# A change to a kernel

A Trainium2 kernel in raw Bass. Each change is traced through the code before it is run; then its result is given, and at the end why.

## The inputs

From the reference program:

~~~python
D_MODEL = 1024
BATCH = 1
SEQ = 256
DEPTH = 1
CHUNK = 64
N_LEFT_CHUNKS = 8
BAND = (N_LEFT_CHUNKS + 1) * CHUNK
ATT_HEADS = 8
HEAD_DIM = 64
ATT_WIDTH = ATT_HEADS * HEAD_DIM
MAX_REL = 128
SGU_BLOCK = 128
SGU_GROUPS = 8
SGU_WIDTH = 512
SGU_GROUP_DIM = SGU_WIDTH // SGU_GROUPS
IN_WIDTH = 3 * ATT_WIDTH + 2 * SGU_WIDTH
N_BRANCHES = 2
N_EXPERTS = 32
TOP_K = 4
D_EXPERT = D_MODEL
SWIGLU_LIMIT = 7.0
SWIGLU_ALPHA = 1.702
EXPERT_BLOCK = 256
N_MOD = 6
EPS = 1e-6
kernel_name = "hybrid_chunk_attn_gmlp_moe_block"
_drawn_inputs = setup_inputs
def setup_inputs(seed: int = 0) -> dict:
    key = jax.random.key(seed)
    ks = jax.random.split(key, 26)
    L, D = DEPTH, D_MODEL
    def nrm(k, shape, scale):
        return jax.random.normal(k, shape, jnp.float32) * scale
    return {
        "x": nrm(ks[0], (BATCH, SEQ, D), 1.0),
        "c": nrm(ks[1], (BATCH, D), 1.0),
        "w_ada": nrm(ks[2], (L, D, N_MOD * D), D ** -0.5),
        "b_ada": nrm(ks[3], (L, N_MOD * D), 0.02),
        "g_pre_mix": 1.0 + nrm(ks[4], (L, D), 0.05),
        "g_post_mix": 1.0 + nrm(ks[5], (L, D), 0.05),
        "w_in": nrm(ks[6], (L, D, IN_WIDTH), D ** -0.5),
        "rel_bias": nrm(ks[7], (L, ATT_HEADS, 2 * MAX_REL + 1), 0.5),
        "sgu_ln_g": 1.0 + nrm(ks[8], (L, SGU_WIDTH), 0.05),
        "sgu_ln_b": nrm(ks[9], (L, SGU_WIDTH), 0.02),
        "w_spatial": nrm(ks[10], (L, SGU_GROUPS, SGU_BLOCK, SGU_BLOCK), 0.5 * SGU_BLOCK ** -0.5),
        "b_spatial": 1.0 + nrm(ks[11], (L, SGU_GROUPS, SGU_BLOCK), 0.1),
        "w_branch_a": nrm(ks[12], (L, ATT_WIDTH, D), ATT_WIDTH ** -0.5),
        "w_branch_b": nrm(ks[13], (L, SGU_WIDTH, D), SGU_WIDTH ** -0.5),
        "w_gate": nrm(ks[14], (L, D, N_BRANCHES * D), D ** -0.5),
        "b_gate": nrm(ks[15], (L, N_BRANCHES * D), 0.02),
        "w_out": nrm(ks[16], (L, D, D), D ** -0.5),
        "g_pre_ffn": 1.0 + nrm(ks[17], (L, D), 0.05),
        "g_post_ffn": 1.0 + nrm(ks[18], (L, D), 0.05),
        "w_router": nrm(ks[19], (L, D, N_EXPERTS), D ** -0.5),
        "b_router": nrm(ks[20], (L, N_EXPERTS), 0.01),
        "w_gate_up": nrm(ks[21], (L, N_EXPERTS, D, 2 * D_EXPERT), D ** -0.5),
        "b_gate_up": nrm(ks[22], (L, N_EXPERTS, 2 * D_EXPERT), 0.02),
        "w_down": nrm(ks[23], (L, N_EXPERTS, D_EXPERT, D), D_EXPERT ** -0.5),
        "b_down": nrm(ks[24], (L, N_EXPERTS, D), 0.02),
    }
def setup_inputs(seed=0):
    import zlib
    import numpy as np
    out = dict(_drawn_inputs(seed))
    spreads = {}
    factors = {'b_gate': 4.127, 'b_gate_up': 6.096, 'b_down': 8.0, 'sgu_ln_g': 3.2, 'sgu_ln_b': 3.494}
    for name, (base, spread) in spreads.items():
        noise = np.random.default_rng([zlib.crc32(name.encode()), seed]).standard_normal(out[name].shape)
        drawn = base * np.exp(spread * noise) if base else spread * noise
        out[name] = __import__('jax').numpy.asarray(drawn.astype(out[name].dtype))
    for name, factor in factors.items():
        out[name] = (out[name] * factor).astype(out[name].dtype)
    return out
~~~

## The kernel

This version passes the check below. Parts that the changes do not touch are left out, as marked.

~~~python
from contextlib import ExitStack
import concourse.bass as bass
from concourse import mybir
ALU = mybir.AluOpType
ACT = mybir.ActivationFunctionType
F32 = mybir.dt.float32
I32 = mybir.dt.int32
BF16 = mybir.dt.bfloat16
AX = mybir.AxisListType
P = 128
TOK, D = 256, 1024
TT = TOK // P
KD = D // P
AW = 512
KA = AW // P
HEADS, HD = 8, 64
NREL = 257
GROUPS = 8
NMOD = 6
NEXP, TOPK = 32, 4
F = 1024
# ... lines 22 to 28 stand in the diff
TAKEN, FILLER = -3e38, 3e38
RANK, COUNT = 2 * NEXP, 4 * NEXP
BW = 3 * P
PAGE = 4096
PAIR = 2 * P
RING = 5
PAGES = [("dve", "ada", 1, 0), ("dve", "ada", 1, 1), ("pe", "q", 0, 0), ("dve", "ada", 0, 0), ("dve", "ada", 0, 1)]
# ... lines 36 to 44 left out
def bias_rows_of(slot, hh):
    return slice(64 * slot + 32 * hh, 64 * slot + 32 * hh + NBR)
def page_of(name, part=0, half=0):
    return [n for n, pg in enumerate(PAGES) if pg[1:] == (name, part, half)][0]
def consumed(n):
    who, name, i, _ = PAGES[n]
# ... lines 51 to 58 left out
def block_program(nc, x, c, w_ada, b_ada, g_pre_mix, g_post_mix, w_in, rel_rev, sgu_ln_g, sgu_ln_b,
                  w_spatial, b_spatial, w_branch_a, w_branch_b, w_gate, b_gate, w_out, g_pre_ffn,
                  g_post_ffn, w_router, b_router, w_gate_up, b_gate_up, w_down, b_down, out):
    with ExitStack() as ctx:
        def sb(name, shape, dt=F32):
            return ctx.enter_context(nc.sbuf_tensor(name, shape, dt))
# ... lines 65 to 68 left out
        arena = sb("arena", [P, 11 * PAGE])
        def page(n, cols=PAGE):
            return arena[:, n * PAGE:n * PAGE + cols]
        def part(start, cols):
            return arena[:, start:start + cols]
        at5 = 5 * PAGE
        x_hat = part(at5, TT * D).rearrange("p (t d) -> p t d", t=TT)
# ... lines 76 to 87 left out
        x_sb = part(at8, TT * D).rearrange("p (t d) -> p t d", t=TT)
# ... lines 89 to 91 left out
        shift = part(at8 + 8192, D)
        scale = part(at8 + 9216, D)
        gain1 = part(at8 + 10240, D)
        yaT = part(at8 + 11264, KA * TOK).rearrange("p (m t) -> p m t", m=KA)
        x1T = part(at8 + 11264, KD * P).rearrange("p (k t) -> p k t", k=KD)
        x_squares = part(at8 + 6144, D)
        c_rows = part(at8 + 5120, P)[0:KD, :]
        col_rows = part(at8 + 5248, P)[0:3 * KD, :]
        mod_rows = part(at8 + 5376, P)[0:2 * KD, :]
        gu_w = [part(b * 4 * PAGE, 4 * PAGE).rearrange("p (k s f) -> p k s f", k=KD, s=2) for b in range(2)]
        dlo_w = [page(9 - b).rearrange("p (k d) -> p k d", k=4) for b in range(2)]
        dhi_w = page(10).rearrange("p (k d) -> p k d", k=4)
        x1_back = page(0, TT * D).rearrange("p (t d) -> p t d", t=TT)
# ... lines 105 to 111 stand in the diff
        rank = sb("rank", [P, TT, NEXP])
# ... lines 113 to 120 stand in the diff
        pick = sb("pick", [96 + NBR, NBR, TB])
        work = sb("work", [P, 3200])
        prob = work[:, 0:2 * BW].rearrange("p (b k) -> p b k", b=2)
        probT = work[:, 768:768 + 2 * BW]
        ln_g = work[:, 1152:1152 + AW]
        ln_b = work[:, 1664:1664 + AW]
        wr = work[:, 2176:2176 + KD * NEXP].rearrange("p (k e) -> p k e", k=KD)
        before = work[:, 2432:2432 + P]
# ... lines 129 to 136 left out
        hgT = work[:, 384:896]
        actT = work[:, 2176:2688]
# ... lines 139 to 141 left out
        glu = work[:, 1664:2176].rearrange("p (h n) -> p h n", h=2)
        lin = work[:, 2176:2688].rearrange("p (h n) -> p h n", h=2)
        sig = work[:, 2688:3200].rearrange("p (h n) -> p h n", h=2)
        chosen = work[:, 0:64].rearrange("p (t e) -> p t e", t=TT)
        expo = work[:, 64:128].rearrange("p (t e) -> p t e", t=TT)
        over = work[:, 128:384].rearrange("p (e m) -> p e m", m=8)
        nblk_f = work[:, 384:448].rearrange("p (w e) -> p w e", w=2)
        small = sb("small", [P, 352])
# ... lines 150 to 175 left out
        UP, TOKS, TURN = (0, 1), 2, 3
        pp = psum("pp", [P, 4, 512])
        po = psum("po", [P, 4, 512])
        bias_rows = nc.dram_tensor("bias_rows", [HEADS, BW], F32)
        gain2_dram = nc.dram_tensor("gain2_dram", [1, D], F32)
        x1_dram = nc.dram_tensor("x1_dram", [P, TT, D], F32)
# ... lines 182 to 188 left out
        s_gain = [sem(f"s_gain{i}") for i in range(4)]
        s_gspill, s_places, s_gback = sem("s_gspill"), sem("s_places"), sem("s_gback")
# ... lines 191 to 193 left out
        s_adasum, s_mod_a, s_mod_v = sem("s_adasum"), sem("s_mod_a"), sem("s_mod_v")
# ... lines 195 to 216 left out
        s_dlo = [sem(f"s_dlo{b}") for b in range(2)]
        s_dhi = [sem(f"s_dhi{r}") for r in range(2)]
# ... lines 219 to 223 left out
        s_gu, s_glu, s_lin, s_sig = sem("s_gu"), sem("s_glu"), sem("s_lin"), sem("s_sig")
        s_tmp, s_actv, s_aT, s_aTev = sem("s_tmp"), sem("s_actv"), sem("s_aT"), sem("s_aTev")
        s_y, s_ysb = sem("s_y"), sem("s_ysb")
        s_fin, s_sqf, s_uf, s_ssf = sem("s_fin"), sem("s_sqf"), sem("s_uf"), sem("s_ssf")
        s_x1b, s_yo, s_out = sem("s_x1b"), sem("s_yo"), sem("s_out")
        ada_v = w_ada[0].rearrange("(k p) n -> p k n", p=P)
        in_v = w_in[0].rearrange("(k p) n -> p k n", p=P)
        gate_v = w_gate[0].rearrange("(k p) n -> p k n", p=P)
        ba_v = w_branch_a[0].rearrange("(k p) n -> p k n", p=P)
# ... lines 233 to 239 stand in the diff
        def page_src(n):
            _, name, i, half = PAGES[n]
            if name == "ada":
                return ada_v[:, 4 * half:4 * half + 4, i * D:(i + 1) * D]
# ... lines 244 to 250 left out
        def page_k(n, k):
            cols = D if PAGES[n][1] in ("ada", "wo", "ba", "bb") else AW
            return page(n % RING)[:, k * cols:(k + 1) * cols]
        def page_landed(eng, n):
            eng.wait_ge(s_page[n % RING], 16 * (n // RING + 1))
        def page_free(eng, n):
            signal, count = consumed(n)
            eng.wait_ge({"dve_page": s_dve_page, "branch": s_br, "wo": s_wo, "proj": s_proj}[signal], count)
        def branch_bank(m):
# ... lines 260 to 265 stand in the diff
            def small_loads(n):
                if n == 0:
                    sp.dma_start(c_rows, c.rearrange("a (k p) -> (a k) p", p=P)).then_inc(s_c, 16)
                    sp.dma_start(brow[:, P - 1:BW], rel_rev[0]).then_inc(s_brow, 16)
# ... lines 270 to 273 left out
                if n == 8:
                    sp.dma_start(gain1, g_post_mix[0:1, :].to_broadcast([P, D])).then_inc(s_gain[1], 16)
                if n == 10:
                    sp.dma_start(ln_g, sgu_ln_g[0:1, :].to_broadcast([P, AW])).then_inc(s_ln, 16)
                    sp.dma_start(ln_b, sgu_ln_b[0:1, :].to_broadcast([P, AW])).then_inc(s_ln, 16)
                    for r in range(2):
                        sp.dma_start(bsb[HD * r:HD * r + HD, :, :],
# ... lines 281 to 287 stand in the diff
            def load_bgu(slot, e):
                for hh in range(2):
                    sp.dma_start(bgu[bias_rows_of(slot, hh), :, :], bgu_v[e]).then_inc(s_bgu[slot], 16)
            def load_gu(slot, e, i):
                sp.dma_start(gu_w[slot][:, 2 * i:2 * i + 2, :, :].rearrange("p k s f -> p (k s f)"),
                             gu_v[e, :, i, :]).then_inc(s_gup[slot][i], 16)
            for n in range(len(PAGES)):
# ... lines 295 to 298 left out
                if n == page_of("wo", 0):
                    sp.wait_ge(s_zero, 2)
                    for j in range(2):
                        sp.dma_start(y_sb[j * TB:j * TB + NEXP, :],
# ... lines 303 to 308 left out
                if n == page_of("ada", 1, 1):
                    sp.dma_start(page(n)[:, 0:2 * D].rearrange("p (k n) -> p k n", k=2),
                                 src[:, 0:2, :]).then_inc(s_split, 16)
                    sp.dma_start(page(n)[:, 2 * D:4 * D].rearrange("p (k n) -> p k n", k=2),
                                 src[:, 2:4, :]).then_inc(s_page[n], 16)
                    continue
                if n == page_of("q"):
                    for half, signal in enumerate((s_qsplit, s_page[n])):
                        cols = slice(half * TOK, (half + 1) * TOK)
                        sp.dma_start(page(n).rearrange("p (k n) -> p k n", k=KD)[:, :, cols],
                                     src[:, :, cols]).then_inc(signal, 16)
                    continue
# ... lines 321 to 333 stand in the diff
            load_gu(1, 1, 2)
# ... lines 335 to 340 stand in the diff
            load_gu(0, 0, 3)
            page_free(sp, page_of("wo", 1))
            load_gu(1, 1, 0)
            sp.wait_ge(s_spill, 16 * TT)
# ... lines 345 to 362 left out
            with sp.Fori(0, NEXP // 2 - 1) as i:
                for slot in range(2):
# ... lines 365 to 367 left out
                    e = sp.value_load(expert_i[0:1, bass.ds(i * 2 + (2 + slot), 1)], min_val=0, max_val=NEXP - 1)
                    load_gu(slot, e, 0)
                    sp.wait_ge(s_gfree, total * 3 + 1)
                    load_gu(slot, e, 1)
# ... lines 372 to 376 left out
                    load_bgu(slot, e)
                    for q in range(2, 4):
                        load_gu(slot, e, q)
                    load_dlo(slot, e)
                    count_blocks(i * 2 + (1 + slot))
            total = sp.snap(done, min_val=1, max_val=NEXP * NBLK)
            last_e = sp.snap(dhi_expert, min_val=0, max_val=NEXP - 1)
            sp.wait_ge(s_dhi_free, total)
            load_dhi(last_e, 0)
# ... lines 386 to 392 stand in the diff
                    cols = slice(half * 512, half * 512 + 512)
                    sp.dma_start(out_v[:, t, cols], y_out[:, t, cols]).then_inc(s_out, 16)
            sp.wait_ge(s_out, 32 * TT)
        @block.gpsimd
        def _(pool):
            g = nc.gpsimd
            g.memset(ident[:], 0.0).then_inc(s_pool, 1)
# ... lines 400 to 402 left out
            g.affine_select(out=ident[:], in_=ident[:], compare_op=ALU.not_equal, fill=1.0, base=0,
# ... lines 404 to 409 left out
            for group in range(4):
                pool.wait_ge(s_const, 3 + group)
                rows = bias_rows_of(group // 2, group % 2)
                g.tensor_copy(pick[rows, :, :], ident[rows, rows].rearrange("r (i a) -> r i a", a=1).to_broadcast(
                    [NBR, NBR, TB])).then_inc(s_const, 1)
            pool.wait_ge(s_brow, 16)
            g.tensor_copy(brow[:, 0:P - 1], brow[:, P - 1:P].to_broadcast([HEADS, P - 1])).then_inc(s_bfill, 1)
# ... lines 417 to 430 left out
            for t in range(TT):
                pool.wait_ge(s_lnn, t + 1)
                pool.wait_ge(s_ln, 32)
                g.tensor_tensor(vv[:, t, :], vv[:, t, :], ln_g, ALU.mult).then_inc(s_lng, 1)
                pool.wait_ge(s_lng, t + 1)
                g.tensor_tensor(vv[:, t, :], vv[:, t, :], ln_b, ALU.add).then_inc(s_lnd, 1)
            pool.wait_ge(s_mod_v, 3)
            pool.dma_start(gain2_dram[:, :], gain2[0:1, :]).then_inc(s_gspill, 16)
# ... lines 439 to 442 left out
            pool.wait_ge(s_gspill, 16)
# ... lines 444 to 456 left out
            for t in range(TT):
                for half in range(2):
                    cols = slice(half * 512, half * 512 + 512)
                    pool.wait_ge(s_x1, 2 * t + half + 1)
                    g.tensor_tensor(h_sb[:, t, cols], x_sb[:, t, cols], scale[:, cols], ALU.mult).then_inc(s_hm, 1)
                for half in range(2):
                    cols = slice(half * 512, half * 512 + 512)
                    pool.wait_ge(s_hr, 2 * t + half + 1)
                    g.tensor_tensor(h_sb[:, t, cols], h_sb[:, t, cols], shift[:, cols], ALU.add).then_inc(s_h2, 1)
        @block.scalar
        def _(act):
            a = nc.scalar
            for n, rows in enumerate((b_gate[:, 0:D], b_gate[:, D:2 * D], g_pre_mix)):
                act.dma_start(col_rows[n * KD:(n + 1) * KD, :],
                              rows.rearrange("a (k p) -> (a k) p", p=P)).then_inc(s_colrows, 16)
            act.dma_start(mod_rows, b_ada[:, 0:2 * D].rearrange("a (k p) -> (a k) p", p=P)).then_inc(s_modrows, 16)
            act.wait_ge(s_cact, 1)
            a.activation(c_sig, c_col, ACT.Sigmoid).then_inc(s_csig, 1)
            for half in range(2):
                act.dma_start(bm[half], b_ada.rearrange("a (n h d) -> h (a n) d", h=2, d=512)[half]).then_inc(s_bm, 16)
# ... lines 477 to 482 left out
            a.activation(rms[:, 0:2], ssq[:, 0:2], ACT.Sqrt, scale=1.0 / D, bias=eps_col).then_inc(s_ssx, 1)
            act.wait_ge(s_xr, 1)
            for t in range(TT):
                a.activation(x_hat[:, t, :], x_sb[:, t, :], ACT.Copy, scale=rstd[:, t:t + 1]).then_inc(s_xhat, 1)
# ... lines 487 to 494 left out
            for k in (0, 1, 2, 3, 6, 7):
                act.wait_ge(s_mixcol, 1 if k < KD // 2 else 2)
                a.activation(hT[:, k, :], xT_bank(k), ACT.Copy, scale=mix_scale[:, k:k + 1]).then_inc(s_hTa, 1)
# ... lines 498 to 510 left out
            a.activation(q_col, pp[:, bank % 4, 0:KA], ACT.Copy, scale=float(HD) ** -0.5).then_inc(s_projev, 1)
# ... lines 512 to 517 left out
            a.copy(shift, po[:, 0:2, :].rearrange("p b n -> p (b n)")).then_inc(s_mod_a, 1)
# ... lines 519 to 538 left out
            for p in range(KA):
# ... lines 540 to 543 left out
                a.copy(probT[:, 0:4 * P], po[:, 2, :])
                a.copy(probT[:, 4 * P:6 * P], po[:, 3, 2 * P:4 * P]).then_inc(s_pTev, 1)
# ... lines 546 to 549 left out
            for t in range(TT):
                for half in range(2):
                    act.wait_ge(s_wo, 1 if t == 0 else 2 + half)
                    a.activation(squares[half], po[:, 2 * t + half, :], ACT.Square,
                                 scale=float(D) ** -0.5,
# ... lines 555 to 559 left out
                for half in range(2):
                    act.wait_ge(s_x1, 2 * t + half + 1)
                    cols = slice(half * 512, half * 512 + 512)
                    a.activation(squares[half], x_sb[:, t, cols], ACT.Square,
                                 scale=float(D) ** -0.5,
# ... lines 565 to 571 left out
                for half in range(2):
                    act.wait_ge(s_hm, 2 * t + half + 1)
                    cols = slice(half * 512, half * 512 + 512)
                    a.activation(h_sb[:, t, cols], h_sb[:, t, cols], ACT.Copy,
                                 scale=rstd[:, 6 + t:7 + t]).then_inc(s_hr, 1)
# ... lines 577 to 581 left out
            for j in range(2):
                a.copy(selgT[j * TB:j * TB + NEXP, :, :].rearrange("p t n -> p (t n)"),
                       pp[0:NEXP, TURN, 0:TOK]).then_inc(s_ysb, 1)
            a.preload_act_table(ACT.Sigmoid)
# ... lines 586 to 589 left out
            act.wait_ge(s_nblk, 1)
            with act.Fori(0, NEXP) as e:
                nb = act.value_load(nblk_i[0:1, bass.ds(e, 1)], min_val=1, max_val=NBLK)
                wide = act.value_load(wide_i[0:1, bass.ds(e, 1)], min_val=0, max_val=NBLK)
                def block_of(m, it, halves):
# ... lines 595 to 608 stand in the diff
                    if m == TB:
                        a.copy(y_sb, pp[:, UP[0], :]).then_inc(s_ysb, 1)
                        return
                    a.copy(y_sb[:, 0:w], pp[:, UP[0], 0:w])
                    a.copy(y_sb[0:m, w:2 * w], pp[m:2 * m, UP[0], 0:w])
                    a.copy(y_sb[2 * m:3 * m, w:2 * w], pp[3 * m:P, UP[0], 0:w]).then_inc(s_ysb, 1)
                with act.Fori(0, nb) as b:
                    act.reg_add(item, item, 1)
                    it = act.snap(item, min_val=1, max_val=NEXP * NBLK)
                    halves = (act.snap(first_half, min_val=1, max_val=2 * NEXP * NBLK), it * 2)
                    with act.If(b < wide):
                        block_of(TB, it, halves)
                    with act.Else():
                        block_of(NARROW, it, halves)
                    act.reg_add(first_half, first_half, 2)
            a.preload_act_table(ACT.Sqrt)
            for t in range(TT):
                act.wait_ge(s_fin, t + 1)
                a.activation(h_sb[:, t, 0:512], po[:, 2 * t, :], ACT.Square,
                             accum_out=ssq[:, 8 + 2 * t:9 + 2 * t]).then_inc(s_sqf, 1)
                act.wait_ge(s_uf, 2 * t + 1)
                a.activation(h_sb[:, t, 512:D], po[:, 2 * t + 1, :], ACT.Square,
                             accum_out=ssq[:, 9 + 2 * t:10 + 2 * t]).then_inc(s_sqf, 1)
                act.wait_ge(s_sqf, 2 * t + 1)
                a.activation(part_ms[:, 2 + t:3 + t], ssq[:, 8 + 2 * t:9 + 2 * t], ACT.Identity, scale=1.0 / D,
# ... lines 634 to 636 left out
                a.activation(rms[:, t:t + 1], ssq[:, 9 + 2 * t:10 + 2 * t], ACT.Sqrt, scale=1.0 / D,
                             bias=part_ms[:, 2 + t:3 + t]).then_inc(s_ssf, 1)
        @block.vector
        def _(dve):
# ... lines 641 to 650 left out
            v.tensor_tensor(c_act, c_col, c_sig, ALU.mult).then_inc(s_cact, 1)
            dve.wait_ge(s_cact, 2)
            def page_sum(n, half, ks):
                pg = page_of("ada", n, half)
                for k in ks:
# ... lines 656 to 658 left out
                    if kk == 0:
                        link(v.tensor_scalar(acc[:, n % 2, :], page_k(pg, k), c_act[:, kk:kk + 1], None, ALU.mult))
                        for h in range(2 if n >= 2 else 0):
                            rows, cols = slice(32 * h, 32 * h + NMOD), slice(512 * h, 512 * h + 512)
                            ins = v.scalar_tensor_tensor(out=acc[rows, n % 2, cols], in0=bm[h],
                                                         scalar=ident[rows, 32 * h + n:32 * h + n + 1],
                                                         in1=acc[rows, n % 2, cols], op0=ALU.mult, op1=ALU.add)
# ... lines 666 to 680 left out
            def mod_bank(n):
                return po[:, 2:4, :] if n % 2 == 0 else po[:, 0:2, :]
            def flat2(ap):
                return ap.rearrange("p b n -> p (b n)")
# ... lines 685 to 689 left out
            for k in range(4):
# ... lines 691 to 697 left out
                for c_half in range(2):
                    cols = slice(c_half * 512, c_half * 512 + 512)
# ... lines 700 to 709 left out
            for c_half in range(2):
                ks = slice(4 * c_half, 4 * c_half + 4)
                dve.wait_ge(s_colsum, c_half + 1)
                v.scalar_tensor_tensor(out=mix_scale[:, ks], in0=pp[:, 3 - c_half, 4:8], scalar=1.0,
                                       in1=mix_gain[:, ks], op0=ALU.add, op1=ALU.mult).then_inc(s_mixcol, 1)
            dve.wait_ge(s_mixcol, 2)
            dve.wait_ge(s_xT, 1)
            for k in (4, 5):
                v.tensor_scalar(hT[:, k, :], xT_bank(k), mix_scale[:, k:k + 1], None, ALU.mult).then_inc(s_hTv, 1)
# ... lines 719 to 725 left out
            for k in (4, 5):
                v.tensor_scalar(hT[:, k, :], xT_bank(k), mix_scale[:, k:k + 1], mix_shift[:, k:k + 1],
                                ALU.mult, ALU.add).then_inc(s_hTv, 1)
# ... lines 729 to 749 left out
            dve.wait_ge(s_gain[1], 16)
            v.tensor_tensor(gain1, gain1, flat2(mod_bank(2)), ALU.mult).then_inc(s_mod_v, 1)
            dve.wait_ge(s_lnsq, 1)
            link(v.reciprocal(rstd[:, 2:4], rms[:, 2:4]))
            for t in range(TT):
                v.tensor_scalar(vv[:, t, :], vv[:, t, :], meanvar[:, t, 0:1], rstd[:, 2 + t:3 + t],
                                ALU.subtract, ALU.mult).then_inc(s_lnn, 1)
            def scores_bias(h):
# ... lines 758 to 761 left out
                v.tensor_tensor(prob[:, h % 2, 0:P], po[:, h % 2, 0:P], bias[:, h, 0:P][:, ::-1], ALU.add)
                link(v.tensor_tensor(prob[:, h % 2, P:BW], po[:, h % 2, P:BW], bias[:, h, :][:, ::-1], ALU.add))
# ... lines 764 to 766 left out
            def normalise(h):
                dve.wait_ge(s_exp, h + 1)
                link(v.reciprocal(prc[:, h % 2, :], psm[:, h % 2, :]))
                v.tensor_scalar(prob[:, h % 2, 0:P], prob[:, h % 2, 0:P], prc[:, h % 2, 0:1], None, ALU.mult)
                v.tensor_scalar(prob[:, h % 2, P:BW], prob[:, h % 2, P:BW], prc[:, h % 2, 1:2], None,
                                ALU.mult).then_inc(s_prob, 1)
            def heads_out(m):
                dve.wait_ge(s_pv, m + 1)
                v.tensor_copy(yaT[:, m, :], po[:, 3, 0:TOK]).then_inc(s_ya, 1)
# ... lines 776 to 779 left out
            for m in range(KA):
                dve.wait_ge(s_sgu, m // 2 + 1)
                src = po[:, 2 + m // 2, (m % 2) * TOK:(m % 2 + 1) * TOK].rearrange("p (b t) -> p b t", b=TT)
                dst = probT[:, 0:TOK]
                link(v.tensor_tensor(dst.rearrange("p (b t) -> p b t", b=TT), src,
                                     bsb[:, m:m + 1, :].to_broadcast([P, TT, P]), ALU.add))
                v.tensor_tensor(ybT[:, m, :], ybT[:, m, :], dst, ALU.mult).then_inc(s_yb, 1)
                dve.wait_ge(s_yb, m + 1)
            def columns_of(row, col, n):
                grid = acc[:, n % 2, :].rearrange("p (k j) -> p k j", k=KD)
                link(v.tensor_tensor(grid, row.rearrange("p (k j) -> p k j", k=KD),
                                     ident[:].rearrange("p (a j) -> p a j", a=1).to_broadcast([P, KD, P]), ALU.mult))
                link(v.tensor_reduce(col, grid, AX.X, ALU.add))
            for p in range(KA):
# ... lines 794 to 804 left out
                if p == 0:
                    dve.wait_ge(s_mod_a, 1)
                    columns_of(shift, shift_col, 3)
# ... lines 808 to 810 left out
            dve.wait_ge(s_gain[2], 16)
            v.scalar_tensor_tensor(out=scale, in0=flat2(mod_bank(4)), scalar=1.0, in1=scale,
                                   op0=ALU.add, op1=ALU.mult).then_inc(s_mod_v, 1)
            dve.wait_ge(s_mod_v, 2)
            columns_of(scale, scale_col, 4)
            def over_experts(col):
                return col.rearrange("p (k a) -> p k a", a=1).to_broadcast([P, KD, NEXP])
            link(v.tensor_tensor(wr_shift, wr, over_experts(shift_col), ALU.mult))
            v.tensor_reduce(wr_shift_sum, wr_shift.rearrange("p k e -> p e k"), AX.X, ALU.add)
# ... lines 820 to 826 stand in the diff
                dve.wait_ge(s_br, m + 1)
                v.tensor_tensor(gates[:, m, :], branch_bank(m)[:, 0:TOK], gates[:, m, :], ALU.mult)
                v.tensor_tensor(gates[:, KD + m, :], branch_bank(m)[:, TOK:2 * TOK], gates[:, KD + m, :],
                                ALU.mult).then_inc(s_mg, 1)
            def weigh(t, half):
                cols = slice(half * 512, half * 512 + 512)
                dve.wait_ge(s_sqh, 2 * t + half + 1)
                v.tensor_tensor(h_sb[:, t, cols], po[:, 2 * t + half, :], gain1[:, cols], ALU.mult).then_inc(s_ug, 1)
# ... lines 835 to 842 left out
            def residual(t):
                link(rstd_of(t, 0))
                dve.wait_ge(s_ug, 2 * t + 2)
                for half in range(2):
                    cols = slice(half * 512, half * 512 + 512)
                    v.scalar_tensor_tensor(out=x_sb[:, t, cols], in0=h_sb[:, t, cols], scalar=rstd[:, 4 + t:5 + t],
                                           in1=x_sb[:, t, cols], op0=ALU.mult, op1=ALU.add).then_inc(s_x1, 1)
# ... lines 850 to 857 left out
            def choose(t):
                dve.wait_ge(s_lg, t + 1)
                link(v.scalar_tensor_tensor(out=logit[:, t, 0:NEXP], in0=pp[:, 2 + t, 0:NEXP],
                                            scalar=rstd[:, 6 + t:7 + t], in1=b_rt, op0=ALU.mult, op1=ALU.add))
                link(v.max(top8[:, t, :], logit[:, t, 0:NEXP]))
                v.tensor_scalar(r1[:, t:t + 1], top8[:, t, 0:1], -1.0, None, ALU.mult).then_inc(s_ngm, 1)
# ... lines 864 to 883 left out
            link(v.tensor_tensor(expo, expo, chosen, ALU.mult))
            link(v.tensor_reduce(r1[:, 4:6], expo, AX.X, ALU.add))
            link(v.reciprocal(r1[:, 6:8], r1[:, 4:6]))
            for t in range(TT):
                ins = v.tensor_scalar(gate_tab[:, t, :], expo[:, t, :], r1[:, 6 + t:7 + t], None, ALU.mult)
# ... lines 889 to 892 left out
            counts = pp[:, 2, COUNT:COUNT + NEXP].rearrange("p (e a) -> p e a", a=1).to_broadcast([P, NEXP, 8])
            steps = iota[:].rearrange("p (a m n) -> p a m n", a=1, n=NARROW)[:, :, :, NARROW - 1]
            link(v.scalar_tensor_tensor(out=over, in0=counts, scalar=-1.0, in1=steps.to_broadcast([P, NEXP, 8]),
# ... lines 896 to 903 left out
            v.scalar_tensor_tensor(out=key, in0=pp[0:NEXP, 2, COUNT:COUNT + NEXP], scalar=float(NEXP), in1=key_add,
                                   op0=ALU.mult, op1=ALU.add)
            link(v.scalar_tensor_tensor(out=rank[:], in0=pp[:, 2, RANK:COUNT].rearrange("p (t e) -> p t e", t=TT),
                                        scalar=1.0, in1=chosen, op0=ALU.add, op1=ALU.mult))
            v.tensor_scalar(rank[:], rank[:], -1.0, None, ALU.add).then_inc(s_tabs, 1)
            item = dve.alloc_register("dve_item")
            dve.reg_mov(item, 0)
            first_half = dve.alloc_register("dve_first_half")
            dve.reg_mov(first_half, 1)
            def block_of(m, it, halves):
# ... lines 914 to 932 stand in the diff
                    ins = v.tensor_scalar(sel[:, t, :], places, rank[:, t, e], None, ALU.is_equal)
                ins.then_inc(s_sel, 1)
                for t in range(TT):
                    for c in range(2):
                        ins = v.tensor_scalar(selg[:, t, c, :], places, rank[:, t, e], gate_tab[:, t, e], ALU.is_equal,
                                              ALU.mult)
                ins.then_inc(s_selg, 1)
            def blocks(nb, wide, e):
                with dve.Fori(0, nb) as b:
                    dve.reg_add(item, item, 1)
                    it = dve.snap(item, min_val=1, max_val=NEXP * NBLK)
                    halves = (dve.snap(first_half, min_val=1, max_val=2 * NEXP * NBLK), it * 2)
                    dve.wait_ge(s_selT, it)
                    select(iota[:, bass.ds(b * TB, TB)], e)
                    with dve.If(b < wide):
                        block_of(TB, it, halves)
                    with dve.Else():
                        block_of(NARROW, it, halves)
# ... lines 951 to 955 left out
            blocks(*place_of(slice(0, 1))[0:2], slice(0, 1))
# ... lines 957 to 962 left out
            link(v.tensor_tensor(picked, values, at_place_T.rearrange("p (a e) -> p a e", a=1).to_broadcast(
                [NEXP, 3, NEXP]), ALU.mult))
# ... lines 965 to 967 left out
            with dve.Fori(1, NEXP) as n:
                nb, wide, e = place_of(bass.ds(n, 1))
                blocks(nb, wide, bass.ds(e, 1))
            dve.wait_ge(s_x1b, 16)
            dve.wait_ge(s_gback, 16)
            for t in range(TT):
                dve.wait_ge(s_fin, t + 1)
                v.tensor_tensor(y_out[:, t, 512:D], po[:, 2 * t + 1, :], gain2[:, 512:D], ALU.mult).then_inc(s_uf, 1)
                dve.wait_ge(s_sqf, 2 * t + 1)
                v.tensor_tensor(y_out[:, t, 0:512], po[:, 2 * t, :], gain2[:, 0:512], ALU.mult).then_inc(s_uf, 1)
            for t in range(TT):
                dve.wait_ge(s_uf, 2 * t + 2)
                dve.wait_ge(s_ssf, t + 1)
                link(v.reciprocal(rstd[:, t:t + 1], rms[:, t:t + 1]))
                for half in range(2):
                    cols = slice(half * 512, half * 512 + 512)
                    v.scalar_tensor_tensor(out=y_out[:, t, cols], in0=y_out[:, t, cols], scalar=rstd[:, t:t + 1],
                                           in1=x1_back[:, t, cols], op0=ALU.mult, op1=ALU.add).then_inc(s_yo, 1)
        @block.tensor
        def _(pe):
            t_ = nc.tensor
            pe.wait_ge(s_const, 1)
            pe.wait_ge(s_c, 16)
            t_.transpose(pp[:, 0, 0:KD], c_rows, ident[0:KD, 0:KD]).then_inc(s_cT, 1)
            pe.wait_ge(s_colrows, 48)
            t_.transpose(pp[:, 1, 0:3 * KD], col_rows, ident[0:3 * KD, 0:3 * KD]).then_inc(s_colT, 1)
# ... lines 994 to 1000 left out
            def column_sums(n, c_half, stop=False):
                for j in range(4):
                    mm = t_.matmul(pp[:, 3 - c_half, 4 * n + j:4 * n + j + 1],
# ... lines 1004 to 1007 left out
            for c_half in range(2):
                t_.matmul(pp[:, 3 - c_half, 0:8].rearrange("p (n j) -> p n j", n=2), mod_rows,
                          ident[0:2 * KD, 0:2 * KD].rearrange("p (n j) -> p n j", n=2)[:, :, 4 * c_half:4 * c_half + 4],
# ... lines 1011 to 1014 left out
            def spin(n):
                for _ in range(n):
                    t_.matmul(pp[:, 0, :], ident[:].bitcast(BF16)[:, 0:P], iota[:].bitcast(BF16), start=True, stop=True,
                              skip_group_check=True)
            spin(2)
            for t in range(TT):
                pe.wait_ge(s_xhat, t + 1)
                for k in range(KD):
                    mm = t_.transpose(xT_bank(k)[:, t * P:(t + 1) * P], x_hat[:, t, k * P:(k + 1) * P], ident[:])
# ... lines 1024 to 1030 left out
            def modulation_sum(n):
                pe.wait_ge(s_dve_page, 2 * n + 2)
                for half in range(2):
                    mm = t_.matmul(po[:, 2 * (1 - n % 2) + half, :], ones[:], acc[:, n % 2, half * 512:(half + 1) * 512],
# ... lines 1035 to 1089 left out
            def spatial():
                pe.wait_ge(s_lnd, TT)
                pe.wait_ge(s_wsm, 1)
                pe.wait_ge(s_mod_v, 1)
# ... lines 1094 to 1157 left out
            for p in range(KA):
# ... lines 1159 to 1171 left out
                for n in range(6):
                    at, col = (2, n * P) if n < 4 else (3, (n - 2) * P)
# ... lines 1174 to 1211 left out
            pe.wait_ge(s_mod_v, 3)
# ... lines 1213 to 1223 left out
            for k in range(KD):
# ... lines 1225 to 1227 left out
                if k == 1:
                    pe.wait_ge(s_wr2, 1)
                    t_.matmul(pp[:, 3, NEXP:2 * NEXP], ones[:], wr_shift_sum, start=True, stop=True,
# ... lines 1231 to 1235 left out
            t_.matmul(pp[:, 2, RANK:RANK + NEXP], before, chosen[:, 0, :], start=True, stop=True,
                      skip_group_check=True).then_inc(s_gfree, 2)
            t_.matmul(pp[:, 2, RANK + NEXP:COUNT + NEXP].rearrange("p (c e) -> p c e", c=2), ones[:],
                      chosen[:, 0:1, :].to_broadcast([P, 2, NEXP]), start=True, stop=False, skip_group_check=True)
# ... lines 1240 to 1243 left out
            for b in range(4):
                mm = t_.matmul(po[:, b, :], zeros[:, 0:P], zeros, start=True, stop=False, skip_group_check=True)
# ... lines 1246 to 1249 left out
            for col, table in ((RANK + NEXP, before), (COUNT, ones[:])):
                mm = t_.matmul(pp[:, 2, col:col + NEXP], table, chosen[:, 1, :], start=False, stop=True,
# ... lines 1252 to 1254 left out
            for t in range(TT):
                mm = t_.transpose(pp[0:NEXP, TURN, t * P:(t + 1) * P], gate_tab[:, t, :], ident[:])
# ... lines 1257 to 1260 left out
            def combine(it, last=False):
                pe.wait_ge(s_ysb, it + 1)
                for t in range(TT):
                    for j in range(2):
                        mm = t_.matmul(po[:, 2 * t + j, :], selgT[j * TB:(j + 1) * TB, t, :],
                                       y_sb[j * TB:(j + 1) * TB, :], start=False, stop=last, skip_group_check=True)
                    if last:
                        mm.then_inc(s_fin, 1)
# ... lines 1269 to 1276 stand in the diff
                    for j in range(tiles):
                        if (t, j) == (TT - 1, tiles - 1):
                            pe.wait_ge(s_ysb, it + 1)
                        mm = t_.matmul(pp[j * m:(j + 1) * m, TOKS, 0:w], sel[:, t, 0:m],
# ... lines 1281 to 1303 stand in the diff
                        pe.wait_ge(s_gup[slot][k // 2], landed)
# ... lines 1305 to 1322 stand in the diff
                                      ident[:])
                mm.then_inc(s_selT, 1)
                pe.wait_ge(s_dlo[slot], landed)
                order = sorted(range(KD), key=lambda k: (k >= 4, k >= 6, k % q >= q // 2, k))
# ... lines 1327 to 1333 stand in the diff
                    if n == KD - 1:
                        pe.wait_ge(s_selTev, it)
                    wd = dlo_w[slot][:, k, :] if k < 4 else dhi_w[:, k - 4, :]
                    at = (k % q) * P + (k // q) * m
                    for j in range(tiles):
                        mm = t_.matmul(pp[j * m:(j + 1) * m, UP[0], 0:w], actT[:, at:at + m],
# ... lines 1340 to 1350 left out
            with pe.Fori(0, NEXP // 2) as i:
                for slot in range(2):
                    nb = pe.snap(next_nb, min_val=1, max_val=NBLK)
                    wide = pe.snap(next_wide, min_val=0, max_val=NBLK)
                    def next_place():
                        place = pe.snap((i * 2 + (slot + 1)) % NEXP, min_val=0, max_val=NEXP - 1)
                        pe.reg_mov(next_nb, pe.value_load(nblk_i[0:1, bass.ds(place, 1)], min_val=1, max_val=NBLK))
                        pe.reg_mov(next_wide, pe.value_load(wide_i[0:1, bass.ds(place, 1)], min_val=0, max_val=NBLK))
                    with pe.Fori(0, nb) as b:
                        pe.reg_add(item, item, 1)
                        it = pe.snap(item, min_val=1, max_val=NEXP * NBLK)
                        halves = (pe.snap(first_half, min_val=1, max_val=2 * NEXP * NBLK), it * 2)
                        landed, dhi_landed = i * 16 + 16, i * 32 + 16 * (slot + 1)
                        with pe.If(b >= wide):
                            block_of(NARROW, it, halves, slot, landed, dhi_landed, next_place)
                        with pe.Else():
                            block_of(TB, it, halves, slot, landed, dhi_landed, next_place)
# ... lines 1368 to 1371 left out
_INS = ["x", "c", "w_ada", "b_ada", "g_pre_mix", "g_post_mix", "w_in", "rel_bias", "sgu_ln_g", "sgu_ln_b",
        "w_spatial", "b_spatial", "w_branch_a", "w_branch_b", "w_gate", "b_gate", "w_out", "g_pre_ffn",
        "g_post_ffn", "w_router", "b_router", "w_gate_up", "b_gate_up", "w_down", "b_down"]
_OUTS = [((1, TOK, D), "float32")]
def kernel(**inputs):
# ... lines 1377 to 1389 left out
    for i, (shape, dtype) in enumerate(_OUTS):
# ... lines 1391 to 1395 left out
~~~

## The check

Each version is built for the chip and then run in the instruction-level simulator with its race detector on. The run must end, and the outputs must be finite and agree with the reference within bounds. A version can fail by a data race, a semaphore race, a deadlock, NaN or inf, wrong values, a read of memory that it has not written, or a refusal by the build. The simulator fills memory that was never written with NaN and refuses most reads of bytes that still belong to an earlier tile.

## Change 1, to the kernel above

~~~diff
--- before.py
+++ after.py
@@ -22,7 +22,7 @@
 TB = 64
 NARROW = 32
 NBLK = TOK // TB
-BR = 256
+BR = 512
 NBR = F // BR
 LIMIT, ALPHA, EPS = 7.0, 1.702, 1e-6
 NEG = -1e30
@@ -105,7 +105,8 @@
         y_out = page(1, TT * D).rearrange("p (t d) -> p t d", t=TT)
         h_sb = sb("h_sb", [P, TT, D])
         acc = h_sb
-        gain2 = sb("gain2", [P, D])
+        gain2_bias = sb("gain2_bias", [P, D + BR])
+        gain2 = gain2_bias[:, 0:D]
         ident = sb("ident", [P, P])
         ones = sb("ones", [P, P])
         iota = sb("iota", [P, TOK])
@@ -113,8 +114,8 @@
         gate_tab = sb("gate_tab", [P, TT, NEXP])
         tabs = sb("tabs", [NEXP, 3, NEXP], I32)
         nblk_i, wide_i, expert_i = tabs[:, 0, :], tabs[:, 1, :], tabs[:, 2, :]
-        bgu = sb("bgu", [96 + NBR, 2, BR])
-        bm = [bgu[32 * h:32 * h + NMOD, :, :].rearrange("p s f -> p (s f)") for h in range(2)]
+        bgu = gain2_bias[0:96 + NBR, D - BR:D + BR].rearrange("p (s f) -> p s f", s=2)
+        bm = [gain2_bias[32 * h:32 * h + NMOD, D:D + BR] for h in range(2)]
         grids = gain2[0:NEXP, 0:16 * NEXP].rearrange("p (n e) -> p n e", e=NEXP)
         key_add, place_rank, key, key_T, larger, at_place, at_place_T = [grids[:, n, :] for n in range(7)]
         values, picked, picked_cols = grids[:, 7:10, :], grids[:, 10:13, :], grids[:, 13:16, :]
@@ -233,7 +234,7 @@
         bb_v = w_branch_b[0].rearrange("(k p) n -> p k n", p=P)
         wo_v = w_out[0].rearrange("(k p) n -> p k n", p=P)
         gu_v = w_gate_up[0].rearrange("e (g p r) n -> e p g (r n)", p=P, r=2)
-        dn_v = w_down[0].rearrange("e (g p r) n -> e p g (r n)", p=P, r=2)
+        dn_v = w_down[0].rearrange("e (g p r) n -> e p g (r n)", p=P, r=4)
         bgu_v = b_gate_up[0].rearrange("e (s r f) -> e r s f", s=2, r=NBR)
         x_v = x[0].rearrange("(t p) d -> p t d", p=P)
         out_v = out[0].rearrange("(t p) d -> p t d", p=P)
@@ -260,6 +261,8 @@
             return pp[:, (m + 1) % 4, :]
         def xT_bank(k):
             return po[:, k // 2, (k % 2) * TOK:(k % 2 + 1) * TOK]
+        def parts_of(m, halves):
+            return (tuple(enumerate(halves)), 1) if m == TB else (((0, halves[1]),), 2)
         block = ctx.enter_context(nc.Block())
         @block.sync
         def _(sp):
@@ -281,7 +284,7 @@
                                      bs_v[r:r + 1].to_broadcast([HD, KA, P])).then_inc(s_bs, 16)
                 if n == 14:
                     sp.dma_start(scale, g_pre_ffn[0:1, :].to_broadcast([P, D])).then_inc(s_gain[2], 16)
-                    sp.dma_start(gain2[:], g_post_ffn[0:1, :].to_broadcast([P, D])).then_inc(s_gain[3], 16)
+                    sp.dma_start(gain2, g_post_ffn[0:1, :].to_broadcast([P, D])).then_inc(s_gain[3], 16)
                     sp.dma_start(wr, w_router[0].rearrange("(k p) e -> p k e", p=P)).then_inc(s_wr, 16)
                     sp.dma_start(b_rt, b_router[0:1, :].to_broadcast([P, NEXP])).then_inc(s_wr, 16)
             bs_v = b_spatial[0].rearrange("(m r) t -> r m t", r=2)
@@ -321,13 +324,11 @@
                 sp.dma_start(page(n % RING).rearrange("p (k n) -> p k n", k=src.shape[1]),
                              src).then_inc(s_page[n % RING], 16)
             def load_dlo(slot, e):
-                sp.dma_start(dlo_w[slot].rearrange("p (g r) d -> p g (r d)", r=2),
-                             dn_v[e, :, 0:2, :]).then_inc(s_dlo[slot], 16)
+                sp.dma_start(dlo_w[slot].rearrange("p k d -> p (k d)"),
+                             dn_v[e, :, 0, :]).then_inc(s_dlo[slot], 16)
             def load_dhi(e, r):
                 sp.dma_start(dhi_w[:, 2 * r:2 * r + 2, :].rearrange("p k d -> p (k d)"),
-                             dn_v[e, :, 2 + r, :]).then_inc(s_dhi[r], 16)
-            load_bgu(0, 0)
-            load_bgu(1, 1)
+                             dn_v[e, :, 1, 2 * r * D:2 * (r + 1) * D]).then_inc(s_dhi[r], 16)
             page_free(sp, page_of("gate", 3))
             load_gu(0, 0, 0)
             sp.wait_ge(s_pv, KA)
@@ -335,6 +336,9 @@
             page_free(sp, page_of("ba"))
             for slot, i in ((0, 1), (0, 2), (1, 3)):
                 load_gu(slot, slot, i)
+            sp.wait_ge(s_gspill, 16)
+            load_bgu(0, 0)
+            load_bgu(1, 1)
             sp.wait_ge(s_merged, KD)
             load_dlo(0, 0)
             sp.wait_ge(s_wo0, 1)
@@ -386,7 +390,7 @@
             sp.wait_ge(s_y, total)
             load_dhi(last_e, 1)
             sp.dma_start(x1_back, x1_dram[:, :, :]).then_inc(s_x1b, 16)
-            sp.dma_start(gain2[:], gain2_dram[0:1, :].to_broadcast([P, D])).then_inc(s_gback, 16)
+            sp.dma_start(gain2, gain2_dram[0:1, :].to_broadcast([P, D])).then_inc(s_gback, 16)
             for t in range(TT):
                 for half in range(2):
                     sp.wait_ge(s_yo, 2 * t + half + 1)
@@ -595,14 +599,15 @@
                     w = D * m // P
                     act.wait_ge(s_turn, it)
                     a.copy(hgT[:, 0:w], pp[:, TURN, 0:w]).then_inc(s_turned, 1)
-                    for hh in range(2):
-                        act.wait_ge(s_glu, halves[hh])
-                        a.activation(sig[:, hh, 0:w // 2], glu[:, hh, 0:w // 2], ACT.Sigmoid,
-                                     scale=ALPHA).then_inc(s_sig, 1)
-                    for hh in range(2):
-                        act.wait_ge(s_aT, halves[hh])
-                        a.copy(actT[:, hh * w // 2:(hh + 1) * w // 2],
-                               pp[:, (TOKS, TURN)[hh], 0:w // 2]).then_inc(s_aTev, 1)
+                    parts, n_signals = parts_of(m, halves)
+                    for hh, n in parts:
+                        act.wait_ge(s_glu, n)
+                        a.activation(sig[:, hh, :], glu[:, hh, :], ACT.Sigmoid,
+                                     scale=ALPHA).then_inc(s_sig, n_signals)
+                    for hh, n in parts:
+                        act.wait_ge(s_aT, n)
+                        a.copy(actT[:, hh * PAIR:(hh + 1) * PAIR],
+                               pp[:, (TOKS, TURN)[hh], 0:PAIR]).then_inc(s_aTev, n_signals)
                     act.wait_ge(s_selT, it + 1)
                     a.copy(selgT.rearrange("p t n -> p (t n)"), pp[:, TOKS, 0:TT * P]).then_inc(s_selTev, 1)
                     act.wait_ge(s_y, it)
@@ -820,7 +825,7 @@
             v.tensor_tensor(wr, wr, over_experts(scale_col), ALU.mult).then_inc(s_wr2, 1)
             dve.wait_ge(s_adasum, 6)
             dve.wait_ge(s_gain[3], 16)
-            v.tensor_tensor(gain2[:], gain2[:], flat2(mod_bank(5)), ALU.mult).then_inc(s_mod_v, 1)
+            v.tensor_tensor(gain2, gain2, flat2(mod_bank(5)), ALU.mult).then_inc(s_mod_v, 1)
             v.memset(y_sb, 0.0).then_inc(s_zero, 1)
             v.memset(selgT, 0.0).then_inc(s_zero, 1)
             for m in range(KD):
@@ -914,19 +919,19 @@
                 w = D * m // P
                 dve.wait_ge(s_hg, it)
                 v.tensor_copy(hg[:, 0:w], pp[:, TOKS, 0:w]).then_inc(s_hgs, 1)
-                for hh in range(2):
-                    n = halves[hh]
-                    up, x_glu, x_lin, x_sig = (pp[:, UP[hh], 0:w], glu[:, hh, 0:w // 2], lin[:, hh, 0:w // 2],
-                                               sig[:, hh, 0:w // 2])
+                parts, n_signals = parts_of(m, halves)
+                for hh, n in parts:
+                    up, x_glu, x_lin, x_sig = pp[:, UP[hh], :], glu[:, hh, :], lin[:, hh, :], sig[:, hh, :]
                     dve.wait_ge(s_gu, n)
-                    v.tensor_scalar(x_glu, up[:, 0:w // 2], LIMIT, None, ALU.min).then_inc(s_glu, 1)
-                    v.tensor_scalar(x_lin, up[:, w // 2:w], LIMIT, -LIMIT, ALU.min, ALU.max).then_inc(s_lin, 1)
+                    v.tensor_scalar(x_glu, up[:, 0:PAIR], LIMIT, None, ALU.min).then_inc(s_glu, n_signals)
+                    v.tensor_scalar(x_lin, up[:, PAIR:2 * PAIR], LIMIT, -LIMIT, ALU.min,
+                                    ALU.max).then_inc(s_lin, n_signals)
                     dve.wait_ge(s_lin, n)
                     v.scalar_tensor_tensor(out=x_lin, in0=x_lin, scalar=1.0, in1=x_glu, op0=ALU.add,
-                                           op1=ALU.mult).then_inc(s_tmp, 1)
+                                           op1=ALU.mult).then_inc(s_tmp, n_signals)
                     dve.wait_ge(s_tmp, n)
                     dve.wait_ge(s_sig, n)
-                    v.tensor_tensor(x_sig, x_lin, x_sig, ALU.mult).then_inc(s_actv, 1)
+                    v.tensor_tensor(x_sig, x_lin, x_sig, ALU.mult).then_inc(s_actv, n_signals)
             def select(places, e):
                 dve.wait_ge(s_tabs, 1)
                 for t in range(TT):
@@ -1269,8 +1274,13 @@
             def block_of(m, it, halves, slot, landed, dhi_landed, next_place):
                 tiles, w = P // m, D * m // P
                 q = w // P
-                def half_of(j, hh):
-                    return (2 * j + hh, slice(0, PAIR)) if w > PAIR else (j, slice(hh, PAIR, 2))
+                parts, n_signals = parts_of(m, halves)
+                def columns_of(j, hh):
+                    return (j, hh) if m == TB else (j // 2, j % 2)
+                def up_of(j, hh):
+                    return pp[j * m:(j + 1) * m, UP[hh], :].rearrange("p (s n c) -> p s n c", s=2, c=2)
+                def pairs(cols, h):
+                    return cols.rearrange("p s (n h c) -> p s h n c", h=2, c=2)[:, :, h, :, :]
                 pe.wait_ge(s_bgu[slot], landed * 2)
                 pe.wait_ge(s_sel, it)
                 for t in range(TT):
@@ -1281,23 +1291,21 @@
                                        h_sb[:, t, j * w:(j + 1) * w], start=(t == 0), stop=(t == TT - 1))
                 mm.then_inc(s_hg, 1)
                 for j in range(tiles):
-                    for hh in range(2):
-                        rows = bias_rows_of(slot, hh)
-                        r, cols = half_of(j, hh)
-                        t_.matmul(pp[j * m:(j + 1) * m, UP[hh], 0:w].rearrange("p (s f) -> p s f", s=2),
-                                  pick[rows, r, 0:m], bgu[rows, :, cols], start=True, stop=False,
+                    for hh, _ in parts:
+                        g, h = columns_of(j, hh)
+                        rows = bias_rows_of(slot, h)
+                        t_.matmul(up_of(j, hh), pick[rows, g, 0:m], pairs(bgu[rows, :, :], h), start=True, stop=False,
                                   skip_group_check=True)
                 pe.wait_ge(s_hgs, it)
                 for i in range(q):
                     mm = t_.transpose(pp[:, TURN, i * P:(i + 1) * P],
                                       hg[:, i // 2 * PAIR + i % 2:(i // 2 + 1) * PAIR:2], ident[:])
                 mm.then_inc(s_turn, 1)
-                def turn_half(hh):
-                    pe.wait_ge(s_actv, halves[hh])
-                    for i in range(q // 2):
-                        mm = t_.transpose(pp[:, (TOKS, TURN)[hh], i * P:(i + 1) * P], sig[:, hh, i:w // 2:q // 2],
-                                          ident[:])
-                    mm.then_inc(s_aT, 1)
+                def turn_part(hh, n):
+                    pe.wait_ge(s_actv, n)
+                    for i in range(2):
+                        mm = t_.transpose(pp[:, (TOKS, TURN)[hh], i * P:(i + 1) * P], sig[:, hh, i:PAIR:2], ident[:])
+                    mm.then_inc(s_aT, n_signals)
                 pe.wait_ge(s_turned, it)
                 for k in range(KD):
                     if k % 2 == 0:
@@ -1305,18 +1313,18 @@
                         if k:
                             mm.then_inc(s_gfree, 1)
                     at = (k % q) * P + (k // q) * m
-                    for hh in range(2):
+                    for hh, _ in parts:
                         for j in range(tiles):
-                            r, cols = half_of(j, hh)
-                            mm = t_.matmul(pp[j * m:(j + 1) * m, UP[hh], 0:w].rearrange("p (s f) -> p s f", s=2),
-                                           hgT[:, at:at + m], gu_w[slot][:, k, :, r * PAIR:(r + 1) * PAIR][:, :, cols],
+                            g, h = columns_of(j, hh)
+                            mm = t_.matmul(up_of(j, hh), hgT[:, at:at + m],
+                                           pairs(gu_w[slot][:, k, :, g * BR:(g + 1) * BR], h),
                                            start=False, stop=(k == KD - 1), skip_group_check=True)
                         if k == KD - 1:
-                            mm.then_inc(s_gu, 1)
+                            mm.then_inc(s_gu, n_signals)
                 combine(it)
-                turn_half(0)
-                turn_half(1)
-                pe.wait_ge(s_aTev, halves[0])
+                for hh, n in parts:
+                    turn_part(hh, n)
+                pe.wait_ge(s_aTev, parts[0][1])
                 pe.wait_ge(s_selg, it)
                 for t in range(TT):
                     mm = t_.transpose(pp[:, TOKS, t * P:(t + 1) * P], selg[:, t, :, :].rearrange("p c j -> p (c j)"),
@@ -1327,7 +1335,7 @@
                 for n, k in enumerate(order):
                     if k in (4, 6):
                         pe.wait_ge(s_dhi[k // 2 - 2], dhi_landed)
-                    if n == 2:
+                    if n == 2 and m == TB:
                         pe.wait_ge(s_aTev, halves[1])
                     if n == 4:
                         next_place()
~~~

### Trace

1. The hunks in order.
- `BR` 256 to 512, so `NBR = F // BR` goes 4 to 2; `pick` becomes [98, 2, 64].
- `gain2` and `bgu` become views of `gain2_bias` [P, 1536]. `bgu` is columns 512:1536 of partitions 0:98; `bm` is columns 1024:1536.
- `dn_v` takes r=4.
- `parts_of` is new: two parts with 1 signal for TB, one part with 2 signals for NARROW.
- The `gain2` loads lose `[:]`.
- `load_dlo` and `load_dhi` are resliced, and `load_bgu(0, 0)` and `load_bgu(1, 1)` move behind `s_gspill`.
- ACT and DVE `block_of` run over `parts`; glu, lin, sig and actT are used at 256 columns per part.
- PE `block_of`: `columns_of`, `up_of`, `pairs`, `turn_part`; banks UP, TOKS, TURN; semaphores `s_gu`, `s_aT`, `s_aTev`.

2. Space. Before: gain2 4096 B plus bgu 2 × 256 × 4 = 2048 B, 6144 B in all. After: 1536 × 4 = 6144 B. `pick` shrinks from 1024 B to 512 B. No growth.

3. Down weights. F row = 512g + 4p + r, g in 0..1. `load_dlo` takes g=0, so `dlo_w[:, k]` holds row 4p+k. `load_dhi(e, r)` takes g=1 and columns `2 * r * D:2 * (r + 1) * D`, so k=4+2r and the next one hold rows 512+4p+(k-4). Row for every k: 512(k//4) + 4p + k%4.

4. TB features. m=64, tiles=2, w=512, q=4. `columns_of(j, hh)` is (j, hh). `pairs` picks feature 512j + 4n + 2hh + c into bank position s·256 + 2n + c. `sig[:, hh, i:PAIR:2]` is c=i, so after transposing, actT column 256hh + 128i + 64j + row holds feature 512j + 4n + 2hh + i. The down matmul reads `at = (k % q) * P + (k // q) * m`, meaning k%4 = 2hh+i and k//4 = j. This equals the row from step 3.

5. NARROW features. m=32, tiles=4, w=256, q=2, one part. Tile j carries g=j//2, h=j%2, feature 512(j//2) + 4n + 2(j%2) + i at actT column 128i + 32j + row. `at` for k gives i=k%2, j=k//2: feature 512(k//4) + 4n + k%4. It matches, k=5 for example: i=1, j=2, feature 512+4n+1. The output w=256 in UP[0] for y is unchanged.

6. Bias. `bgu_v[e]` is [r=2, s=2, f=512]. `pick[rows, g, 0:m]` is one in row g of two, so row g of `bgu[rows]` is chosen, and `pairs(..., h)` takes the same features as the weights. Both operands hold 2·128·2 = 512 elements, one bank. `start=True` covers the whole bank on the quadrants of tile j, so later groups in other quadrants keep their bits.

7. Row tiles. Does NARROW make two row tiles write one bank? j=0 uses rows at 64·slot, j=1 rows at 64·slot+32, both in UP[0], in quadrants 0 and 1. The Trainium skill's PSUM page quotes AWS that different row tiles cannot access one bank at once, while its measured collision is for one bank and quadrant. These are different quadrants. The point stays a risk on the quoted rule, not a shown fault.

8. Counts. Block 1: `halves` = (1, 2). NARROW waits for 2 on `s_gu`, `s_glu`, `s_lin`, `s_tmp`, `s_sig`, `s_actv`, `s_aT`, `s_aTev`, each raised by 2 once. TB raises 1 then 1. Block 5 has (9, 10) and either form reaches 10. The last block it=N reaches 2N. An increment of 2 on an engine instruction already appears as `then_inc(s_gfree, 2)`. `if n == 2 and m == TB` drops a wait already met by `pe.wait_ge(s_aTev, parts[0][1])`, which is `halves[1]` for NARROW. `s_gfree` is still raised at k=2, 4, 6.

9. actT over lin (both `work[:, 2176:2688]`). ACT writes columns 256hh..256hh+255 after `s_aT`, which follows `s_actv`, the last DVE read of `lin[:, hh]`. The next DVE write of lin follows `s_gu` of the next block, behind this block's down matmuls on PE, which complete in order. Closed. UP[0] is overwritten by the down product only after `s_aTev`, hence after the DVE reads; the next bias write follows the printed wait for `s_ysb` at it+1.

10. Start-up overlap. `bm` at columns 1024:1536 lies outside `gain2`, so the g_post_ffn load does not touch it. The last `bm` use is in the ada 5 page sum, before `gain2` is multiplied by `mod_bank(5)` and raises `s_mod_v` to 3. Pool waits for 3, spills row 0, and raises `s_gspill`; SP waits for 16, then loads bgu. That orders the gain2 write, the spill read and the bm reads before the bgu write. `grids` uses columns 0:512 and bgu starts at 512, so they are disjoint. The spill depends on no bgu load, so no cycle appears.

11. End overlap. SP runs `total = sp.snap(done, ...)`, waits for `s_dhi_free`, loads `load_dhi(last_e, 0)`, then `sp.wait_ge(s_y, total)`, `load_dhi(last_e, 1)`, the x1_back load and `sp.dma_start(gain2, gain2_dram[0:1, :].to_broadcast([P, D]))`. This writes columns 0:1024 on all 128 partitions. Are bgu reads over by then?

12. Which blocks does `total` cover? The final loop trip i=14, slot=1 ends in `count_blocks(30)`, and the last expert place is 31. Independently: PE at i=15, slot=1 waits with `dhi_landed` = 15·32 + 32 = 512, the 32nd load on `s_dhi[1]`, which is `load_dhi(last_e, 1)`. That load follows the `s_y` wait, so `total` cannot include place 31, or the passing code would have hung. Place 31 sits in slot 1 and still has all its down work, and its gate/up work may be wholly ahead.

13. What does place 31 read? `bias_rows_of(1, hh)` is partitions 64:66 and 96:98, and `pairs(bgu[rows, :, :], h)` with s=0 reads `gain2_bias` columns 512:1024. The reload writes those same bytes. The PE waits before the bias matmuls are `s_bgu[slot]`, `s_sel`, `s_ysb` and none for `s_gback`. SP has only `s_y` of the previous block, raised by PE before it enters place 31. Nothing orders the reload against these reads, and a second block of place 31 would read the bias even later.

14. Was this safe before? `gain2` was its own tensor whose only other tenant was `grids`, so the reload needed no bias wait. The x1_back reload goes to page 0, in `gu_w[0]`, slot 0, already finished at `total`; only the new alias is exposed.

15. Weighing. Layout, counts, start-up aliasing and space close. The row-tile remark in step 7 is only possible. Step 13 is an unordered DMA write against PE reads on every schedule, because no wait connects them. If it went unreported, the last expert's glu bias would become gain values. The forecast is that the race detector reports the gain2 reload against the bias matmuls of the last expert.

Verdict before the run: it fails with a data race (chance of passing: 4 in 100).

### Result

The version failed with a data race.

~~~text
RaceCondition: Single-core race (core 0)
WRITE(gain2_bias) without proper synchronization with prior op WRITE(gain2_bias) that updates s_bgu1 to 496, but this WRITE only waited on s_bgu1 >= 480. Both are SDMA packets (numbered per (queue, engine) ring, over the whole run, in the order their producers registered them): prior is packets on HWDGE queue of SP (qSPDynamicHW) engines 0,1 (#323 on engine 0); current is packets on HWDGE queue of SP (qSPDynamicHW) engines 0,1,2,3,4,5,6,7,8,9,10,11,12,13,14,15 (#331 on engine 0): the two DMAs spray these bytes over their engines differently (or the simulator does not know which engine moves wh [cut]
Prior Instruction I-311 :  SP DMACopy out=[dt.float32@gain2_bias_set+98816:[[1536, 2], [512, 2], [1, 512]], R64[SP_bcreg0_lo:SP_bcreg0_hi]] in=[dt.float32@in_b_gate_up_dram_set:R[SP_tmp_309][[512, 2], [1024, 2], [1, 512]], R64[SP_bcreg0_lo:SP_bcreg0_hi]] queue=qSPDynamicHW mode=Copy oob_is_err=True cce_op=AluOpType.bypass single_packet=False ant_dge_precooked=True  update:S[s_bgu1]+=16
Current Instruction I-367 :  SP DMACopy out=[dt.float32@gain2_bias_set:[[1536, 128], [1, 1024]]] in=[dt.float32@gain2_dram_set:[[0, 128], [1, 1024]]] queue=qSPDynamicHW mode=Copy oob_is_err=True cce_op=AluOpType.bypass single_packet=False ant_dge_precooked=True  update:S[s_gback]+=16
~~~

## Trying a fix

Step 13 found this unordered reload. The message's I-367 is that reload; it meets I-311, the first half of place 31's bias load (496 = 31 × 16), instead of the matmul reads. While the reload lands on bytes that `bgu` shares, the repair must order it after both, and `s_fin` follows the last block.

~~~diff
--- before.py
+++ after.py
@@ -391,4 +391,5 @@
             load_dhi(last_e, 1)
             sp.dma_start(x1_back, x1_dram[:, :, :]).then_inc(s_x1b, 16)
+            sp.wait_ge(s_fin, 1)
             sp.dma_start(gain2, gain2_dram[0:1, :].to_broadcast([P, D])).then_inc(s_gback, 16)
             for t in range(TT):
~~~

PE raises `s_fin` only in the last `combine`, behind every bias matmul and its wait for `s_bgu[1]` at 512, so the reload follows both bias loads and all reads. The second increment follows the counted one. Both `load_dhi` calls precede the new wait, and the last combine needs no `s_gback`, so no cycle appears. What remains is a value or race fault that this early stop hid. Chance of passing: 88 in 100.

The patched version passed the check.

The pass confirms that waiting for `s_fin` orders the reload; the patched version was not run on a chip. That the counted `combine` stands behind the last block rests on a left-out call. The patch cures the fault and keeps the change, but gives up the reload's overlap with place 31. Only columns 512:1024 are shared, so a split reload could hold back that half alone.

## Why change 1 failed

The deciding rule is on the Trainium skill's DMA page: one queue does not order the writes of two DMAs; a wait for the first one's completion does. Before change 1, `bgu` and `gain2` were separate tensors, so the reload needed no wait for the bias loads or their reads.

A chip could be harmed too: the last expert's glu bias could become gain values, or rows of the reloaded gain could keep bias values (not run).

The trace in hindsight. Steps 11 to 13 decided it, but they weighed the reload only against the matmul reads. Step 15 is false in "reports the gain2 reload against the bias matmuls of the last expert": the report names the bias load's own write. The read hazard of step 13 is real in the code, though no message shows it; the patched version orders both. Step 15's "would become gain values" holds only if the reload lands after the bias load and before the matmuls read. Step 12 rested on the passing code not hanging, since the register lines are left out; the reported count agrees with it. The row-tile doubt of step 7 remains in the patched version, and its simulator pass does not settle the chip.

To carry over. When two buffers are made to share bytes, check that each load into one is ordered after every earlier load and read of those bytes through the other. For a reload at the kernel's tail this includes the last expert's loads and reads, not just those of the expert before it.
